# A change to a kernel

A Trainium2 kernel in raw Bass. Each change is traced through the code before it is run; then its result is given, and at the end why.

## The inputs

From the reference program:

~~~python
D_MODEL = 1024
BATCH = 1
SEQ = 256
DEPTH = 2
N_A = DEPTH // 2
N_B = DEPTH - N_A
D_FF = 2816
LRU_WIDTH = D_MODEL
LRU_BLOCKS = 4
LRU_BW = LRU_WIDTH // LRU_BLOCKS
CONV_W = 4
LRU_C = 8.0
N_HEADS = 16
HEAD_DIM = 64
D_ATTN = N_HEADS * HEAD_DIM
Q_BLOCK = 128
EPS = 1e-6
GRID_W = 64
CTX_LEN = 256
FOUR_GROUPS = 4
FOUR_GC = D_MODEL // 8
FOUR_WIDTH = FOUR_GROUPS * FOUR_GC
NA_HEADS = 8
NA_HEAD_DIM = D_MODEL // 16
NA_WIDTH = NA_HEADS * NA_HEAD_DIM
NA_WIN_ROWS = 8
NA_WIN_COLS = 16
POOL_SIZES = (2, 4, 8, 16)
POOL_GC = D_MODEL // len(POOL_SIZES)
MLP_HIDDEN = 4 * D_MODEL
N_MOD = 6
RMS_EPS = 1e-6
N_EVEN = (DEPTH + 1) // 2
N_ODD = DEPTH // 2
_drawn_inputs = setup_inputs
def setup_inputs(seed=0):
    out = dict(first_inputs(seed))
    for name, value in second_inputs(seed + 1).items():
        if name != "x":
            out[name + "_2"] = value
    return out
def setup_inputs(seed=0):
    import zlib
    import numpy as np
    out = dict(_drawn_inputs(seed))
    spreads = {}
    factors = {'ffn1_norm': 8.0,
     'mix_norm': 4.568,
     'a_b_r': 8.0,
     'a_b_i': 8.0,
     'kv_norm': 5.112,
     'k_norm': 8.0,
     'q_norm': 8.0,
     'ffn2_norm': 8.0,
     'norm1_g_2': 7.466,
     'norm2_g_2': 14.7,
     'q_norm_g_2': 24.853,
     'k_norm_g_2': 8.0,
     'rpb_2': 64.0,
     'pool_scale_2': 28.168}
    for name, (base, spread) in spreads.items():
        noise = np.random.default_rng([zlib.crc32(name.encode()), seed]).standard_normal(out[name].shape)
        drawn = base * np.exp(spread * noise) if base else spread * noise
        out[name] = __import__('jax').numpy.asarray(drawn.astype(out[name].dtype))
    for name, factor in factors.items():
        out[name] = (out[name] * factor).astype(out[name].dtype)
    return out
~~~

## The kernel

This version passes the check below. Parts that the changes do not touch are left out, as marked.

~~~python
from contextlib import ExitStack
import numpy as np
from concourse import bass, mybir
F32 = mybir.dt.float32
F32R = mybir.dt.float32r
ALU = mybir.AluOpType
ACT = mybir.ActivationFunctionType
AX_X = mybir.AxisListType.X
P = 128
D = 1024
T = 256
NC = D // P
FF = 2816
FFS = FF // P
MLP = 4096
MLS = MLP // P // 2
# ... lines 17 to 28 left out
HOME = {"ffn0": range(0, 4), "ffn1": range(4, 8), "ffn2": range(8, 13), "ffn3": range(13, 18), "mlp0": range(18, 22),
        "mlp1": range(22, 24)}
CTX_GROUPS = [[0, 1], [4, 5]]
MODS_AT = {"ffn0": [0] * 6 + [1] * 16, "ffn1": [0] * 6 + [1] * 16, "ffn2": [0] * 4 + [1, 1, 2, 1, 2, 1] + [1] * 12,
           "ffn3": [0] * 4 + [1, 1, 2, 1, 2, 1] + [1] * 12, "mlp0": [0] * 6 + [2] * 8 + [0] * 2, "mlp1": [0] * 6 + [1] * 8 + [0] * 2}
# ... lines 34 to 46 left out
PHASES = [("ffn0", 0), ("rec", 8), ("gates", 12), ("wout", 8), ("ffn1", 0),
          ("k", 8), ("v", 8), ("ffn2", 0), ("q", 8), ("wo", 8), ("ffn3", 0),
          ("k2", 4), ("f2", 4), ("q2", 4), ("v2", 4), ("four", 2), ("woe", 8), ("mlp0", 0), ("pool", 2), ("mlp1", 0)]
# ... lines 50 to 54 left out
UNITS = _n
# ... lines 56 to 94 left out
OPS = {n: i for i, n in enumerate("ffn0 mix0 y ffn1 kv ffn2 mix1 att ffn3 even mixed mlp0 pool mlp1".split())}
ACC = {n: i for i, n in enumerate("ffn0 rec gate wout ffn1 k v ffn2 q wo ffn3 k2 fq2 v2 woe mlp0 pool mlp1".split())}
RD = {n: i for i, n in enumerate("ffn0 rec gate wout ffn1 k v ffn2 wo ffn3 k2 fq2 v2 woe mlp0 pool mlp1".split())}
# ... lines 98 to 112 left out
TOKENS = MLS - 2
# ... lines 114 to 120 left out
TURN_AT = {"ffn0": 0, "ffn1": 1, "ffn2": 2, "ffn3": 3, "mlp0": 4, "mlp1": 5}
FF_TOKENS = FFS - 3
STEPS = {"ffn0": 0, "ffn1": FFS, "ffn2": 2 * FFS, "ffn3": 3 * FFS, "mlp0": 4 * FFS, "mlp1": 4 * FFS + MLS}
class Signals:
    def __init__(self, sem):
# ... lines 126 to 140 left out
        self.acc_ready = sem("acc_ready")
        self.acc_read = sem("acc_read")
# ... lines 143 to 150 left out
        self.up_scaled = sem("up_scaled")
# ... lines 152 to 265 left out
def build(nc, stream, x_in, ctx_in, small, consts, late, poolmat, tab, out):
    with ExitStack() as es:
# ... lines 268 to 273 left out
        hid_hi_t = sb("hid_hi", 2 * 512, F32R)
        hid_lo_t = sb("hid_lo", 2 * 512, F32R)
# ... lines 276 to 286 left out
        psum = es.enter_context(nc.psum_tensor("psum", [P, 8, 512], F32))
# ... lines 288 to 296 left out
        tok_home = {"ffn0": buf[2][:, :].rearrange("p (k t) -> p k t", k=4), "ffn1": buf[2][:, :].rearrange("p (k t) -> p k t", k=4), "ffn2": buf[3][:, :].rearrange("p (k t) -> p k t", k=4), "ffn3": buf[2][:, :].rearrange("p (k t) -> p k t", k=4),
                    "mlp0": buf[1][:, :].rearrange("p (k t) -> p k t", k=4), "mlp1": buf[1][:, :].rearrange("p (k t) -> p k t", k=4)}
        ps_hi, ps_lo = (pool_sh[:, 2 * NC * n:2 * NC * (n + 1)].rearrange("p (k t) -> p k t", k=NC) for n in range(2))
        ps_hif = pool_sh[:, 0:2 * NC].bitcast(F32).rearrange("p (k t) -> p k t", k=NC)
        hid_hi = hid_hi_t[:, :].rearrange("p (s t) -> p s t", s=2)
        hid_lo = hid_lo_t[:, :].rearrange("p (s t) -> p s t", s=2)
# ... lines 303 to 309 left out
        zeros = hid_hi[:, 0, :]
# ... lines 311 to 333 left out
        def part(l, n, k=None, c=0):
            if k is None:
                return mod[:, l, NC * n:NC * (n + 1), c]
            return mod[:, l, NC * n + k, c:c + 1]
# ... lines 338 to 343 left out
        def bank2(b):
            return psum[:, b, :].rearrange("p (k t) -> p k t", k=2)
# ... lines 346 to 349 left out
        S = Signals(sem)
# ... lines 351 to 373 left out
        def _(pool):
# ... lines 375 to 404 left out
            for n, name in enumerate(NORMS):
                if name == "ffn0":
                    sum_groups("ffn0")
                if name == "ctx":
                    pool.wait_ge(S.acc_ready, 4 * ACC["wout"] + 4)
                    pool.dma_start(buf[3][:, :], ctx_in).then_inc(S.ctx_in, 16)
                    sum_groups("ffn1")
                if name == "woe":
                    sum_groups("ffn2")
                    sum_groups("ffn3")
                    pool.wait_ge(S.acc_ready, 4 * ACC["ffn3"] + 4)
# ... lines 416 to 425 left out
            sum_groups("mlp1")
        @block.scalar
        def _(act):
# ... lines 429 to 443 left out
            def pump_to(last):
                while nxt[0] <= min(last, UNITS - 1):
                    split_hi(nxt[0])
                    nxt[0] += 1
            def pump_one(last):
                if nxt[0] <= min(last, UNITS - 1):
                    split_hi(nxt[0])
                    nxt[0] += 1
            def x_updated(name, b):
# ... lines 453 to 455 left out
                else:
                    act.wait_ge(S.acc_read, 4 * RD[name] + b + 1)
# ... lines 458 to 490 left out
            def swiglu(name):
                c0, h0 = AT[name], STEPS[name]
                def hidden(j, ahead=0, early=0):
# ... lines 494 to 500 left out
                    act.wait_ge(S.up_scaled, h0 + j + 1)
# ... lines 502 to 514 left out
            def context_hi(k):
                act.wait_ge(S.ctx_full, k + 1)
                sc.activation(u_hi[:, k, T:2 * T], ck(buf[3])[:, k, :], ACT.Identity, bias=part(0, 0, k, 1))\
                  .then_inc(S.ctx_hi, 1)
            def shift_operand(l):
                sc.activation(m_hi[:, :, T:TS], part(l, 3).unsqueeze(2).broadcast_to([P, NC, 2]), ACT.Copy)\
# ... lines 521 to 528 left out
            def sqrelu(name):
                c0, h0, m = AT[name], STEPS[name], int(name == "mlp1")
                assert nxt[0] == c0 + AHEAD + 2
                last = min(end_of(name) + 4, UNITS)
                def pumped(j):
                    return min(unit_at(name, "up", j + 1) + 1 + RING + int(MODS_AT[name][j + 1] > 0), last - 1 - 2 * (j == MLS - 2)) if j + 1 < MLS else last - 1
                def relu(j):
                    act.wait_ge(S.up_scaled, h0 + j + 1)
# ... lines 537 to 545 left out
                def hi(j):
# ... lines 547 to 549 left out
                    sc.activation(hid_hi[:, j % 2, :], h32, ACT.Copy).then_inc(S.hid_hi_ready, 1)
                def both_hi(k):
                    act.wait_ge(S.both_full, NC * m + k + 1)
                    sc.activation(m_both[:, k, 0:T], ck(buf[3])[:, k, :], ACT.Identity, bias=part(m, 3, k)).then_inc(S.both_hi, 1)
                relu(0)
                relu(1)
                hi(0)
                pump_to(c0 + RING - 1)
                relu(2)
                hi(1)
                pump_to(c0 + 9)
                hi(2)
                pump_to(pumped(2))
                for j in range(3, MLS):
                    (relu if j < WIDE else copy_sums)(j)
                    if j < MLS - 2:
                        pump_one(pumped(j))
                    hi(j)
                    if j == MLS - 2:
# ... lines 569 to 574 left out
                    if name == "mlp0" and j == 8:
                        sc.activation(ps_hi, part(1, 0).unsqueeze(2).broadcast_to([P, NC, 2]), ACT.Copy)\
# ... lines 577 to 600 left out
            for b in range(4):
                act.wait_ge(S.acc_read, 4 * RD["rec"] + b + 1)
# ... lines 603 to 610 left out
            def r_gate(n):
# ... lines 612 to 614 left out
                for k in (2 * n, 2 * n + 1):
                    sc.activation(r[:, k, :], bank2(n)[:, k % 2, :], ACT.Tanh, bias=ty("brh", k), scale=0.5).then_inc(S.r_read, 1)
            def i_gate(n):
                act.wait_ge(S.i_ready, n + 1)
                for k in (2 * n, 2 * n + 1):
                    sc.activation(ig[:, k, :], bank2(n)[:, k % 2, :], ACT.Tanh, bias=ty("bih", k), scale=0.5).then_inc(S.i_read, 1)
# ... lines 621 to 633 left out
            def gelu(b):
                act.wait_ge(S.acc_read, 4 * RD["gate"] + b + 1)
# ... lines 636 to 688 left out
            for b in range(4):
                act.wait_ge(S.acc_ready, 4 * ACC["k"] + b + 1)
# ... lines 691 to 708 left out
            def q_squares(h):
                for tt in range(2):
                    act.wait_ge(S.acc_ready, 4 * ACC["q"] + 2 * h + tt + 1)
# ... lines 712 to 776 left out
            normed_operand(0, lambda k: part(0, 0, k))
            pump_to(AT["q2"] + 1)
            act.wait_ge(S.ms_psum, NRM["ffn3"] + 1)
            for j in range(4):
                act.wait_ge(S.acc_ready, 4 * ACC["k2"] + j + 1)
# ... lines 782 to 790 left out
            for tt in range(2):
                act.wait_ge(S.acc_ready, 4 * ACC["fq2"] + tt + 1)
# ... lines 793 to 800 left out
            def mixed_hi(g):
# ... lines 802 to 804 left out
                sc.activation(hid_hi[:, g % 2, 0:T], psum[:, 6, 0:T], ACT.Copy).then_inc(S.mixed_hi, 1)
# ... lines 806 to 810 left out
            for b in range(2):
                act.wait_ge(S.acc_read, 4 * RD["fq2"] + 2 * b + 2)
# ... lines 813 to 844 left out
            def na_hi(m):
                act.wait_ge(S.na_o, m + 1)
                sc.activation(u_hi[:, 4 + m, 0:T], bank2(7)[:, m % 2, :], ACT.Copy).then_inc(S.operand_hi, 1)
            na_exp(0)
            na_exp(1)
            for kt in range(2):
                act.wait_ge(S.acc_ready, 4 * ACC["v2"] + kt + 1)
# ... lines 852 to 864 left out
            act.wait_ge(S.acc_ready, 4 * ACC["woe"] + 1)
# ... lines 866 to 871 left out
            pump_to(AT["mlp1"] + 2)
            sc.preload_act_table_set("sqrt_and_others")
            act.wait_ge(S.mod_biased, 1)
            pump_to(AT["mlp1"] + 3)
            for b in range(4):
                mlp_hi("mlp0", "H1", b)
                if b == 0:
                    shift_operand(1)
                sc.activation(buf[4][:, half(b)], x_t[:, half(b)], ACT.Square).then_inc(S.tok_sq, 1)
            pump_to(AT["mlp1"] + 4)
            def copy_shift(h):
                act.wait_ge(S.shift_rows, h + 1)
                sc.activation(buf[1][:, half(h)], psum[:, 2 + h, :], ACT.Copy).then_inc(S.shift_copied, 1)
            copy_shift(0)
            act.wait_ge(S.tok_ms, 1)
            sc.activation(ty("tok", 2, 2), ty("tok", 0, 2), ACT.Sqrt).then_inc(S.tok_root, 1)
            copy_shift(1)
            mlp_hi("pool", "H2", 0)
            for b in range(4):
                if b < 3:
                    mlp_hi("pool", "H2", b + 1)
                square(NRM["pool"], x_t, b)
            pump_to(AT["mlp1"] + AHEAD + 1)
# ... lines 895 to 902 stand in the diff
            nxt = [0]
            chain = [0]
            def link(ins):
                chain[0] += 1
                ins.then_inc(S.dve_chain, 1)
                dve.wait_ge(S.dve_chain, chain[0])
            def split_lo(c):
                if c in MOD_UNIT:
                    modulate(c, *MOD_UNIT[c])
                    return
                u = slice((c % RING) * UNIT, (c % RING + 1) * UNIT)
                if c in WHOLE:
                    dve.wait_ge(raw_landed[c % RING // 2], 16 * (c // RING + 1))
                    ve.tensor_copy(whole[c - WHOLE[0]], raw[:, u]).then_inc(S.lo_ready, 1)
                    return
                dve.wait_ge(S.hi_ready, SPLIT[c])
                ve.tensor_tensor(w_lo[:, u], raw[:, u], w_hi[:, u].bitcast(F32), ALU.subtract).then_inc(S.lo_ready, 1)
            macs = [0]
            def accumulate(acc, w, k, which):
                c = ty("cond", 2 * k + which)
                if k == 0:
                    return ve.tensor_scalar(acc, w, c, None, ALU.mult)
                return ve.scalar_tensor_tensor(acc, w, c, acc, ALU.mult, ALU.add)
# ... lines 926 to 954 left out
            def pump_to(last):
                while nxt[0] <= min(last, UNITS - 1):
                    split_lo(nxt[0])
                    nxt[0] += 1
            def pump_one(last):
                if nxt[0] <= min(last, UNITS - 1):
                    split_lo(nxt[0])
                    nxt[0] += 1
            def acc_ready(name, b):
                dve.wait_ge(S.acc_ready, 4 * ACC[name] + b + 1)
# ... lines 965 to 979 left out
            def update_x(name, coef=None, banks=range(4)):
                for b in banks:
                    acc_ready(name, b)
                    if coef is None or isinstance(coef, float):
                        ins = ve.scalar_tensor_tensor(x_t[:, half(b)], psum[:, b, :], coef or 1.0, x_t[:, half(b)],
                                                      ALU.mult, ALU.add)
                    else:
                        for k in (2 * b, 2 * b + 1):
                            ins = ve.scalar_tensor_tensor(x[:, k, :], bank2(b)[:, k % 2, :], coef(k), x[:, k, :],
                                                          ALU.mult, ALU.add)
                    ins.then_inc(S.acc_read, 1)
            def gain_operand_lo(op, gain, first=0, end=NC):
                for k in range(first, end):
# ... lines 993 to 1002 left out
            def update_and_operand(name, op, gain, coef, t0=0):
                for b in range(5):
                    if b < 4:
                        acc_ready(name, b)
                        ve.scalar_tensor_tensor(x_t[:, half(b)], psum[:, b, :], coef, x_t[:, half(b)],
                                                ALU.mult, ALU.add).then_inc(S.acc_read, 1)
# ... lines 1009 to 1015 left out
            def update_first(name, op, gain, coef, t0=0):
                def update(b):
                    acc_ready(name, b)
                    ve.scalar_tensor_tensor(x_t[:, half(b)], psum[:, b, :], coef, x_t[:, half(b)], ALU.mult, ALU.add)\
                      .then_inc(S.acc_read, 1)
# ... lines 1021 to 1034 left out
            def shift_operand(l):
                dve.wait_ge(S.shift_hi, l + 1)
                ve.tensor_tensor(m_lo[:, :, T:TS], part(l, 3).unsqueeze(2).broadcast_to([P, NC, 2]),
# ... lines 1038 to 1069 left out
            def swiglu(name):
                c0, h0 = AT[name], STEPS[name]
                def hidden(j, between=0):
                    dve.wait_ge(S.up_ready, h0 + j + 1)
                    b, both = UP_BANK[j], t2.rearrange("p (k t) -> p k t", k=2)
                    if j < PLAIN:
                        ve.tensor_tensor(both, bank2(b), over2(rstd[:, :]), ALU.mult).then_inc(S.up_scaled, 1)
                    else:
# ... lines 1078 to 1081 left out
                        ve.tensor_tensor(both, both, over2(rstd[:, :]), ALU.mult).then_inc(S.up_scaled, 1)
# ... lines 1083 to 1100 left out
            def context_operand(k):
# ... lines 1102 to 1105 left out
                if k:
                    dve.wait_ge(S.ctx_hi, k)
                    ve.scalar_tensor_tensor(u_lo(k - 1, T), cx[:, k - 1, :], part(0, 0, k - 1, 1),
                                            u_hif[:, k - 1, T:2 * T], ALU.add, ALU.subtract).then_inc(S.ctx_lo, 1)
            def add_bias(l, at, end, c=0):
                link(ve.tensor_tensor(mod[:, l, at:end, c], mod[:, l, at:end, c],
                                      prm[:, COL["bmod"] + 48 * l + at:COL["bmod"] + 48 * l + end], ALU.add))
            def modulation_in(last):
                dve.wait_ge(S.mod_in, 16 * (last + 1))
            def scale_gain(dst, l, n, gain, c=0):
                link(ve.scalar_tensor_tensor(ty(dst, n=NC), part(l, n, c=c), 1.0, col(gain, n=NC), ALU.add, ALU.mult))
            def sqrelu(name):
                c0, h0, m = AT[name], STEPS[name], int(name == "mlp1")
                gain = "H2" if m else "G2"
                assert nxt[0] == c0 + (AHEAD + 2 if name == "mlp0" else AHEAD)
                last = min(end_of(name) + 4, UNITS)
                def pumped(j):
                    return min(unit_at(name, "up", j + 1) + 1 + RING, last - 1 - 2 * (j == MLS - 2)) if j + 1 < MLS else last - 1
                def scaled(j, dst, shift, bank):
                    dve.wait_ge(S.up_ready, h0 + j + 1)
                    ve.tensor_copy(ty(shift, n=2).unsqueeze(2), psum[:, bank:bank + 2, T:T + 1])
                    ve.tensor_tensor(dst.rearrange("p (k t) -> p k t", k=2), psum[:, bank:bank + 2, 0:T],
                                     over2(rstd[:, :]), ALU.mult).then_inc(S.up_scaled, 1)
                def added(j):
                    bank = 4 + 2 * (j % 2)
                    dve.wait_ge(S.up_copied, 4 * (FFS - PLAIN) + m * (MLS - WIDE) + j - WIDE + 1)
                    ve.tensor_tensor(t2.rearrange("p (k t) -> p k t", k=2), psum[:, bank:bank + 2, 0:T], mlp_sums, ALU.add)\
                      .then_inc(S.up_scaled, 1)
                def squared(j):
# ... lines 1135 to 1140 left out
                    else:
                        dve.wait_ge(S.up_scaled, h0 + j + 1)
                        ve.scalar_tensor_tensor(h32, t2, 0.0, t2, ALU.max, ALU.mult).then_inc(S.hid_f32, 1)
                def low(j):
                    dve.wait_ge(S.hid_hi_ready, h0 + j + 1)
                    ve.tensor_tensor(hid_lo[:, j % 2, :], h32, hid_hif[:, j % 2, :], ALU.subtract).then_inc(S.hid_ready, 1)
# ... lines 1147 to 1149 left out
                def both_lo(k):
                    dve.wait_ge(S.both_hi, NC * m + k + 1)
                    ve.scalar_tensor_tensor(m_both[:, k, T:2 * T], v[:, k, :], part(m, 3, k), m_bothf[:, k, 0:T], ALU.add, ALU.subtract)\
# ... lines 1153 to 1168 left out
                for j in range(3, MLS):
# ... lines 1170 to 1173 left out
                    if 3 < j < MLS - 2:
                        pump_one(pumped(j))
                    squared(j)
                    if 3 < j < MLS - 2:
# ... lines 1178 to 1185 left out
                    if m and j == MLS - 1:
                        modulation_in(HOME["mlp1"][-1])
                        add_bias(1, 40, 48)
                    pump_to(pumped(j))
                    if name == "mlp0" and j == 9:
                        dve.wait_ge(S.pool_shift_hi, 1)
                        ve.tensor_tensor(ps_lo, part(1, 0).unsqueeze(2).broadcast_to([P, NC, 2]), ps_hif, ALU.subtract).then_inc(S.pool_shift_lo, 1)
# ... lines 1193 to 1214 left out
            for b in range(4):
                acc_ready("rec", b)
                ve.tensor_tensor(pad[:, 2 * b:2 * b + 2, CONV - 1:], bank2(b), over2(rstd[:, :]), ALU.mult)\
                  .then_inc(S.acc_read, 1)
# ... lines 1219 to 1247 left out
            def read_gate(b):
                acc_ready("gate", b)
                ve.tensor_tensor(ck(buf[1])[:, 2 * b:2 * b + 2, :], bank2(4 + b), over2(rstd[:, :]), ALU.mult)\
                  .then_inc(S.acc_read, 1)
# ... lines 1252 to 1309 left out
            ve.scalar_tensor_tensor(ty("Gc", n=NC), part(0, 1, c=1), 1.0, col("n1_0", n=NC), ALU.add, ALU.mult)\
# ... lines 1311 to 1331 left out
            for b in range(4):
                ve.tensor_tensor(by_heads(buf[0][:, half(b)]), by_heads(psum[:, b, :]),
                                 ty("ky", 8 * b, 8).unsqueeze(2).broadcast_to([P, 8, HD]), ALU.mult).then_inc(S.acc_read, 1)
            pump_to(AT["ffn2"] + AHEAD - 1)
            for b in range(4):
                acc_ready("v", b)
                ve.tensor_scalar(buf[2][:, half(b)], psum[:, 4 + b, :], ty("kcol", b // 2), None, ALU.mult).then_inc(S.acc_read, 1)
# ... lines 1339 to 1392 left out
            def weight_argument(g):
                dve.wait_ge(S.cum_ready, g + 1)
                z = by_head(z_slots[g % 4])
                ve.tensor_tensor(z[:, :, 0:T], z[:, :, 0:T], bank2(4), ALU.subtract)
                ve.tensor_tensor(z[:, :, T:STICK], z[:, :, T:STICK], bank2(5)[:, 0, :].rearrange("p (h c) -> p h c", h=2),
# ... lines 1398 to 1433 left out
            update_x("ffn3", 0.5)
# ... lines 1435 to 1439 left out
            normed_operand("even", lambda k: ty("G1", k), lambda k: part(0, 0, k))
            scale_gain("G2", 0, 4, "n2_0")
            scale_gain("H1", 1, 1, "n1_1")
            link(ve.tensor_tensor(ty("Gp", n=NC), part(1, 2), col("pscale", n=NC), ALU.mult))
# ... lines 1444 to 1454 left out
            for j in range(4):
                ve.tensor_tensor(by_heads(buf[4][:, half(j)]), by_heads(psum[:, 4 + j, :]),
                                 ty("ky", 8 * j, 8).unsqueeze(2).broadcast_to([P, 8, HD]), ALU.mult).then_inc(S.acc_read, 1)
# ... lines 1458 to 1467 left out
            for b in range(2):
                acc_ready("fq2", 2 + b)
                ve.tensor_copy(buf[0][:, half(2 + b)], psum[:, 2 + b, :]).then_inc(S.acc_read, 2)
            pump_to(AT["woe"])
            def mixed_lo(g):
                dve.wait_ge(S.mixed_hi, g + 1)
                ve.tensor_tensor(hid_lo[:, g % 2, 0:T], psum[:, 6, 0:T], hid_hif[:, g % 2, 0:T], ALU.subtract)\
# ... lines 1475 to 1501 left out
            def na_scores(i):
# ... lines 1503 to 1511 left out
                ve.tensor_tensor_reduce(na_slots[i % 4].rearrange("p (k t) -> p k t", k=2), bank2(4 + hh), bias,
# ... lines 1513 to 1519 left out
            def na_lo(m):
                dve.wait_ge(S.operand_hi, NC * OPS["mixed"] + 4 + m + 1)
                ve.tensor_tensor(u_lo(4 + m), bank2(7)[:, m % 2, :], u_hif[:, 4 + m, 0:T],
# ... lines 1523 to 1525 left out
            for p in range(8):
                na_normalise(2 * p)
                na_normalise(2 * p + 1)
                if p == 0:
                    for kt in range(2, 4):
                        acc_ready("v2", kt)
                        ve.tensor_copy(buf[3][:, half(kt)], psum[:, kt, :]).then_inc(S.acc_read, 2)
# ... lines 1533 to 1543 left out
            for b in range(5):
                if b < 4:
                    update_x("woe", lambda k: part(0, 2, k), [b])
# ... lines 1547 to 1556 left out
            pump_to(AT["mlp1"] + 3)
# ... lines 1558 to 1563 left out
            for b in range(5):
                if b < 4:
                    update_x("mlp0", lambda k: part(0, 5, k), [b])
# ... lines 1567 to 1580 left out
            def scale_z(g):
                dve.wait_ge(S.shift_copied, g // 2 + 1)
                for qt in range(2):
                    ins = ve.scalar_tensor_tensor(ck(buf[3])[:, 2 * g + qt, :], bank2(4 + g)[:, qt, :], tok_scale[:, qt:qt + 1],
                                                  buf[1][:, g * T:(g + 1) * T], ALU.mult, ALU.add)
                ins.then_inc(S.z_scaled, 1)
            def pool_x(g):
                update_x("pool", lambda k: ty("Gp", k), [g])
            scale_z(0)
            scale_z(1)
            scale_z(2)
            pool_x(0)
            mlp_operand("mlp1", "H2", 0)
            pool_x(1)
            scale_z(3)
            mlp_operand("mlp1", "H2", 1)
            pool_x(2)
            mlp_operand("mlp1", "H2", 2)
            pool_x(3)
            add_squares("pool", 0)
            add_squares("pool", 1)
            mlp_operand("mlp1", "H2", 3)
            add_squares("pool", 2)
            add_squares("pool", 3)
# ... lines 1605 to 1611 stand in the diff
            def unit_ready(c, i=0):
                pe.wait_ge(S.lo_ready, RING * i + c + 1)
            def operand(name, k):
                pe.wait_ge(S.operand_ready, NC * OPS[name] + k + 1)
            def read(name, b):
                pe.wait_ge(S.acc_read, 4 * RD[name] + b + 1)
            def norm_sum(name):
                n = NRM[name]
                if name in PE_SUMS:
                    for k in range(NC):
                        pe.wait_ge(S.sq_ready, 4 * n + k // 2 + 1)
                        ins = te.matmul(psum[:, NORM_BANK.get(name, 7), 0:T], ones, buf[4][:, k * T:(k + 1) * T], start=k == 0,
                                        stop=k == NC - 1)
                    ins.then_inc(S.ms_psum, 1)
                    return
                if name in POOL_SUMS:
                    pe.wait_ge(S.ctx_ssq, 1)
                else:
                    pe.wait_ge(S.ssq_ready, DVE_SUMS[name] + 1)
                if n == 0:
                    pe.wait_ge(S.consts_in, 16)
                if name == "ctx":
                    pe.wait_ge(S.k_out, 4)
                te.matmul(psum[:, NORM_BANK.get(name, 7), 0:T], ones, buf[4][:, 0:T], start=True, stop=True)\
                  .then_inc(S.ms_psum, 1)
            def product(dst, c, at, hi, lo, first, last, begins=None):
                w = slice((c % RING) * UNIT + at, (c % RING) * UNIT + at + P)
                ins = te.matmul(dst, w_hi[:, w], hi, start=first, stop=False, skip_group_check=True)
                done = int(begun[0] != c) if begins is None else begins
                if done:
                    ins.then_inc(S.unit_used, done)
                    begun[0] = c
                te.matmul(dst, w_hi[:, w], lo, start=False, stop=False, skip_group_check=True)
                return te.matmul(dst, w_lo[:, w], hi, start=False, stop=last, skip_group_check=True)
            begun = [-1]
            def all_k(c, i, dst, w=T):
                unit_ready(c, i)
                for k in range(NC):
                    hi, lo = (u_hi[:, k, 0:T], u_lo(k)) if w == T else (m_hi[:, k, 0:w], m_lo[:, k, 0:w])
                    ins = product(dst, c, k * P, hi, lo, k == 0, k == NC - 1)
                return ins
            def second_unit(c, dst):
                at = (c % RING) * UNIT
                pe.wait_ge(S.hi_ready, SPLIT[c])
                for k in range(NC):
                    w = slice(at + k * P, at + (k + 1) * P)
                    ins = te.matmul(dst, w_hi[:, w], u_hi[:, k, 0:T], start=k == 0, stop=False, skip_group_check=True)
# ... lines 1659 to 1661 left out
                    te.matmul(dst, w_hi[:, w], u_lo(k), start=False, stop=False, skip_group_check=True)
                unit_ready(c)
                for k in range(NC):
                    ins = te.matmul(dst, w_lo[:, at + k * P:at + (k + 1) * P], u_hi[:, k, 0:T], start=False, stop=k == NC - 1,
                                    skip_group_check=True)
                return ins
            def by_chunk(c, op, dsts, done, w=T, shared=True, between=None):
                unit_ready(c + len(dsts) - 1)
                for k in range(NC):
                    operand(op, k)
                    hi, lo = (u_hi[:, k, 0:T], u_lo(k)) if w == T else (m_hi[:, k, 0:w], m_lo[:, k, 0:w])
                    for s in range(len(dsts)):
                        ins = product(dsts[s], c + s, k * P, hi, lo,
# ... lines 1675 to 1681 left out
            def one_k(c, i, hi, lo, b0, first, last, free=None):
                unit_ready(c, i)
                for n in range(NC):
                    if free and n % 2 == 0:
                        free(n // 2)
                    ins = product(bank2(b0 + n // 2)[:, n % 2, :], c, n * P, hi, lo, first and n % 2 == 0, last)
                    if last and n % 2:
                        ins.then_inc(S.acc_ready, 1)
                return ins
            def project(name, op, b0, free=None, hooks={}, first=0, end=NC, unit0=None):
                for k in range(first, end):
                    operand(op, k)
                    one_k((AT[name] if unit0 is None else unit0) + k - first, 0, u_hi[:, k, 0:T], u_lo(k), b0, k == 0, k == NC - 1,
# ... lines 1695 to 1697 left out
            def diagonal_block(c, n, b0, t0, done, begins=None):
                if n % 2 == 0:
                    unit_ready(c)
                for kk in range(2):
                    for mo in range(2):
                        k = 2 * n + kk
                        ins = product(bank2(b0 + n)[:, mo, :], c, ((n % 2) * 4 + kk * 2 + mo) * P,
# ... lines 1705 to 1707 left out
            def up(c, i, j, bank, h0):
                if not isinstance(j, int) or j > 2:
                    pe.wait_ge(S.up_scaled, h0 + j - 1)
                all_k(c, i, bank2(bank)[:, 0, :])
                all_k(c + 1, i, bank2(bank)[:, 1, :]).then_inc(S.up_ready, 1)
            def wide_hi(c, i, bank, both=u_both):
                at = (c % RING) * UNIT
                pe.wait_ge(S.hi_ready, (RING - 2) * i + SPLIT[c])
                for k in range(NC):
                    ins = te.matmul(bank2(bank), w_hi[:, at + k * P:at + (k + 1) * P], both[:, k, :], start=k == 0, stop=False,
                                    skip_group_check=True)
# ... lines 1719 to 1721 left out
            def wide_lo(c, i, bank, at_half=1, hi=u_hi):
                at = (c % RING) * UNIT
                unit_ready(c, i)
                for k in range(NC):
                    ins = te.matmul(bank2(bank)[:, at_half, :], w_lo[:, at + k * P:at + (k + 1) * P], hi[:, k, 0:T], start=False,
                                    stop=k == NC - 1, skip_group_check=True)
                    if k == 0:
                        first = ins
                return first, ins
            def wide_up(c, i, j, bank, h0, a0):
                if not isinstance(j, int) or j > PLAIN + 1:
                    pe.wait_ge(S.up_added, a0 + j - PLAIN - 1)
                else:
                    pe.wait_ge(S.up_scaled, h0 + j - 1)
                wide_hi(c, i, bank).then_inc(S.unit_used, 1)
                wide_hi(c + 1, i, bank + 1)
                wide_lo(c, i, bank)
                first, last = wide_lo(c + 1, i, bank + 1)
                first.then_inc(S.unit_used, 1)
                last.then_inc(S.up_ready, 1)
                begun[0] = c + 1
            def token_products(b, c, hi, lo, first, last, begins):
                w = slice((c % RING) * UNIT + (b % 2) * 512, (c % RING) * UNIT + (b % 2 + 1) * 512)
                t = slice((b // 2) * P, (b // 2 + 1) * P)
                ins = te.matmul(psum[:, b, :], hi[:, t], w_hi[:, w], start=first, stop=False, skip_group_check=True)
                if begins:
                    ins.then_inc(S.unit_used, 1)
                te.matmul(psum[:, b, :], lo[:, t], w_hi[:, w], start=False, stop=False, skip_group_check=True)
# ... lines 1750 to 1760 stand in the diff
                    pe.wait_ge(S.hid_ready, h0 + j + 1)
                    one_k(c, i, ff_hi[:, slot, :], ff_lo[:, slot, :], 0, False, last)
                def down_tokens(j, slot, c, i=0, first=False, last=False):
                    pe.wait_ge(S.hid_ready, h0 + j + 1)
                    unit_ready(c, i)
                    for b in TURN_ORDER:
                        ins = token_products(b, c, ff_hi[:, slot, :], ff_lo[:, slot, :], first, last, b == 0)
                        if last:
                            ins.then_inc(S.tok_sums, 1)
                    begun[0] = c
                first = [bank2(UP_BANK[j])[:, n, :] for j in range(2) for n in range(2)]
                if name == "ffn0":
                    by_chunk(c0, name, first[:1], S.up_ready)
                    second_unit(c0 + 1, first[1]).then_inc(S.up_ready, 1)
                    up(c0 + 2, 0, 1, UP_BANK[1], h0)
                else:
                    by_chunk(c0, name, first, S.up_ready)
                norm_sum(norm)
                free()
                up(unit_at(name, "up", 2), 0, 2, UP_BANK[2], h0)
                up(unit_at(name, "up", 3), 0, 2, UP_BANK[3], h0)
                pe.wait_ge(S.ms_ready, NRM[norm] + 1)
# ... lines 1783 to 1792 left out
                for j in range(FFS - 4, FFS):
                    wide_up(unit_at(name, "up", j), 0, j, UP_BANK[j], h0, a0)
                    if j < FFS - 1:
                        down_tokens(j - 2, (j - 2) % 4, unit_at(name, "down", j - 2), last=j - 2 == FF_TOKENS - 1)
# ... lines 1797 to 1799 left out
                down(FFS - 1, (FFS - 1) % 4, end_of(name) - 1, last=True)
            def sqrelu(name, norm, between=None):
                c0, h0, m = AT[name], STEPS[name], int(name == "mlp1")
                def up_pair(j):
                    c, bank = unit_at(name, "up", j), 4 + 2 * (j % 2) if j != 2 else 2
                    if j > 2:
                        pe.wait_ge(S.up_scaled, h0 + max(j - 1, 3))
# ... lines 1807 to 1815 left out
                        begun[0] = c + 1
                        return
                    all_k(c, 0, psum[:, bank, 0:TS], w=TS)
                    all_k(c + 1, 0, psum[:, bank + 1, 0:TS], w=TS).then_inc(S.up_ready, 1)
                def down_tokens(j):
                    c, par = unit_at(name, "down", j), j % 2
                    pe.wait_ge(S.hid_ready, h0 + j + 1)
                    halves = [(hid_hi[:, par, n * T:(n + 1) * T], hid_lo[:, par, n * T:(n + 1) * T]) for n in range(2)]
                    if j < TOKENS - 1:
                        for n in range(2):
                            unit_ready(c + n)
                            for b in range(4):
                                if j == 0 and n == 0:
                                    third_read(b)
                                ins = token_products(b, c + n, *halves[n], j == 0 and n == 0, False, b == 0)
                        if j == 0:
                            ins.then_inc(S.first_down, 1)
                    else:
                        unit_ready(c + 1)
                        for b in TURN_ORDER:
                            token_products(b, c, *halves[0], False, False, b == 0)
                            token_products(b, c + 1, *halves[1], False, True, b == 3).then_inc(S.tok_sums, 1)
                    begun[0] = c + 1
# ... lines 1839 to 1847 stand in the diff
                pe.wait_ge(S.shift_lo, 1 if name == "mlp0" else 2)
                by_chunk(c0, name, [psum[:, 4 + n, 0:TS] for n in range(3)], S.up_ready, TS, False, between)
                norm_sum(norm)
                all_k(c0 + 3, 0, psum[:, 7, 0:TS], w=TS).then_inc(S.up_ready, 1)
                up_pair(2)
                pe.wait_ge(S.ms_ready, NRM[norm] + 1)
                down_tokens(0)
                down_tokens(1)
                for j in range(3, MLS - 1):
                    up_pair(j)
                    down_tokens(j - 1)
                up_pair(MLS - 1)
                turn_tokens(name)
                down(TOKENS)
                down(MLS - 1, last=True)
            def busy(count):
                for _ in range(count):
                    te.matmul(psum[:, 0, :], zeros[:, 0:P], zeros, start=True, stop=True, skip_group_check=True)
            pe.wait_ge(S.zeros_set, 1)
            busy(18)
            pe.wait_ge(S.x_front_in, 16)
            busy(4)
            swiglu("ffn0", "start")
            project("rec", "mix0", 0, lambda b: read("ffn0", b), hooks={2: lambda: norm_sum("ffn0")})
            pe.wait_ge(S.ms_ready, NRM["ffn0"] + 1)
            def gate_chunk(k, done):
                unit_ready(GATE_UNITS[k])
                for n in range(NC):
                    ins = product(bank2(4 + n // 2)[:, n % 2, :], GATE_UNITS[k], n * P, u_hi[:, k, 0:T], u_lo(k),
                                  k == 0 and n % 2 == 0, k == NC - 1, begins=done * (n == 0))
                    if k == NC - 1 and n % 2:
                        ins.then_inc(S.acc_ready, 1)
# ... lines 1880 to 1900 left out
            unit_ready(GATE_UNITS[7])
            for n in range(NC):
                for k in (6, 7):
                    ins = product(bank2(4 + n // 2)[:, n % 2, :], GATE_UNITS[k], n * P, u_hi[:, k, 0:T], u_lo(k),
                                  False, k == NC - 1, begins=int(n == (0 if k == 6 else NC - 1)))
                if n % 2:
                    ins.then_inc(S.acc_ready, 1)
# ... lines 1908 to 1910 left out
            for k, c in enumerate(WHOLE):
                unit_ready(c)
                for n in range(NC):
                    ins = te.matmul(bank2(n // 2)[:, n % 2, :], whole[k][:, n * P:(n + 1) * P], ck(buf[1])[:, k, :],
                                    start=k == 0 and n % 2 == 0, stop=False, skip_group_check=True)
            project("wout", "y", 0, first=2, unit0=AT["wout"] + 2)
            swiglu("ffn1", "wout")
            def token_product(dst, c, at, k, tt, first, last, t0=0):
# ... lines 1919 to 1924 left out
                return te.matmul(dst, u_lo(k, t.start, t.stop), w_hi[:, w], start=False, stop=last)
            def project_tokens(name, b0, free, hooks):
                for k in range(NC):
                    operand("kv", k)
                    unit_ready(AT[name] + k)
                    for b in range(4):
# ... lines 1931 to 1933 left out
                        if k == NC - 1:
                            ins.then_inc(S.acc_ready, 1)
                    if k in hooks:
                        hooks[k]()
            def scale_columns():
                pe.wait_ge(S.kv_scale, 1)
                for m, src in enumerate((rstd[:, 0:P], rstd[:, P:T], ms[:, 0:P], ms[:, P:T])):
                    ins = te.matmul(psum[:, 7, KCOL + 2 * m:KCOL + 2 * m + 2], src, ident[:, 0:2], start=m == 0, stop=True,
                                    skip_group_check=True)
# ... lines 1943 to 1956 left out
            def q_unit(u, kks=(0, 1)):
                h, c = u // 4, AT["q"] + u
                unit_ready(c)
                for k in (2 * (u % 4) + kk for kk in kks):
                    operand("mix1", k)
                    for tt in range(2):
                        ins = token_product(psum[:, 2 * h + tt, :], c, (k % 2) * 512, k, tt, k == 0, k == NC - 1)
                        if k == NC - 1:
                            ins.then_inc(S.acc_ready, 1)
# ... lines 1966 to 1978 left out
            for tt in range(2):
                ins = te.matmul(psum[:, 7, KCOL + 2 * tt:KCOL + 2 * tt + 2], eps_ms[:, tt * P:(tt + 1) * P], ident[:, 0:2],
                                start=tt == 0, stop=True, skip_group_check=True)
# ... lines 1982 to 1999 left out
            def sums_after(g):
# ... lines 2001 to 2004 left out
                te.matmul(bank2(4), tri, s[:, :, 0:T], start=True, stop=False, skip_group_check=True)
                te.matmul(bank2(4)[:, :, P:T], ones, s[:, :, T:STICK], start=False, stop=True, skip_group_check=True)
                if g:
                    operand("att", g - 1)
                te.matmul(psum[:, 5, 0:T].rearrange("p (h c) -> p h c", h=2), tri, s[:, :, T:STICK], start=True, stop=True,
                          skip_group_check=True).then_inc(S.cum_ready, 1)
            def attend(g):
                pe.wait_ge(S.w_ready, g + 1)
                for part_, (v0, at, end) in enumerate(((0, 0, T), (D, T, STICK))):
                    for h in range(2):
                        p0, f = HD * h, (2 * g + h) * HD
                        w = z_slots[g % 4][:, h * STICK + at:h * STICK + end]
                        ins = te.matmul(psum[p0:p0 + HD, 5, T + part_ * P:2 * T], buf[2][:, v0 + f:v0 + f + HD], w,
                                        start=part_ == 0, stop=part_ == 1, skip_group_check=True)
                ins.then_inc(S.o_ready, 1)
            def out_products(k, blocks):
                c = AT["wo"] + k
                unit_ready(c)
                for n in blocks:
                    ins = product(bank2(n // 2)[:, n % 2, :], c, n * P, u_hi[:, k, 0:T], u_lo(k),
                                  k == 0 and n % 2 == 0, k == NC - 1)
                    if k == NC - 1 and n % 2:
                        ins.then_inc(S.acc_ready, 1)
# ... lines 2028 to 2054 left out
            unit_ready(AT["k2"] + 3)
            for tt in range(2):
# ... lines 2057 to 2064 left out
                ins.then_inc(S.acc_ready, 1)
            for k in range(NC):
                operand("even", k)
                for tt in range(2):
                    ins = token_product(psum[:, 6 + tt, :], AT["k2"] + k // 2, (k % 2) * 512, k, tt, k == 0, k == NC - 1)
                    if k == NC - 1:
                        ins.then_inc(S.acc_ready, 1)
# ... lines 2072 to 2108 left out
            def group_product(g):
# ... lines 2110 to 2113 left out
                unit_ready(c)
                product(psum[:, 7, 0:T], c, (g % 2) * P, hid_hi[:, g % 2, 0:T], hid_lo[:, g % 2, 0:T], True, True, begins=0)\
# ... lines 2116 to 2129 left out
            for k in range(NC):
                c = AT["f2"] + k // 2
                if k % 2 == 0:
                    unit_ready(c)
                for tt in range(2):
                    ins = token_product(psum[:, tt, :], c, (k % 2) * 512, k, tt, k == 0, k == NC - 1)
                    if k == NC - 1:
                        ins.then_inc(S.acc_ready, 1)
                if k == 5:
                    turn_keys2()
            for k in range(NC):
                c = AT["q2"] + k // 2
                if k % 2 == 0:
                    unit_ready(c)
                for tt in range(2):
                    ins = token_product(psum[:, 2 + tt, :], c, (k % 2) * 512, k, tt, k == 0, k == NC - 1)
                    if k == NC - 1:
                        ins.then_inc(S.acc_ready, 1)
# ... lines 2148 to 2150 left out
            for k in range(NC):
                c = AT["v2"] + k // 2
                if k % 2 == 0:
                    unit_ready(c)
                for tt in range(4):
# ... lines 2156 to 2158 left out
                    if k == NC - 1:
                        ins.then_inc(S.acc_ready, 1)
# ... lines 2161 to 2191 left out
            def na_attend(m):
# ... lines 2193 to 2195 left out
                for kt in range(4):
                    for hh in range(2):
                        p0, f = HD * hh, (2 * m + hh) * HD
                        w = pt[hh].rearrange("p (k q) -> p k q", k=4)
                        ins = te.matmul(bank2(7)[p0:p0 + HD, m % 2, :], vt[:, kt, f:f + HD], w[:, kt, :],
                                        start=kt == 0, stop=kt == 3, skip_group_check=True)
                ins.then_inc(S.na_o, 1)
            def mix_products(k, blocks):
                operand("mixed", k)
                c = AT["woe"] + k
                unit_ready(c)
                for n in blocks:
# ... lines 2208 to 2212 left out
                    ins = product(bank2(n // 2)[:, n % 2, :], c, n * P, u_hi[:, k, 0:T], u_lo(k),
                                  k == 0 and n % 2 == 0, k == NC - 1, begins=3 if k == 0 and n == 0 else None)
                    if k == NC - 1 and n % 2:
                        ins.then_inc(S.acc_ready, 1)
# ... lines 2217 to 2230 left out
            def pool_block(dst, g, at, hi, lo, first):
                c = AT["pool"] + g // 2
                w = slice((c % RING) * UNIT + ((g % 2) * 4 + at * 2) * P, (c % RING) * UNIT + ((g % 2) * 4 + at * 2 + 2) * P)
                ins = te.matmul(dst, hi, w_hi[:, w], start=first, stop=False, skip_group_check=True)
                te.matmul(dst, lo, w_hi[:, w], start=False, stop=False, skip_group_check=True)
                return ins, te.matmul(dst, hi, w_lo[:, w], start=False, stop=at == 1, skip_group_check=True)
            def pool_channels(g, halves=(0, 1)):
                if g % 2 == 0:
                    unit_ready(AT["pool"] + g // 2)
                for kk in halves:
                    k = 2 * g + kk
                    operand("pool", k)
                    for qt in range(2):
                        t = slice(qt * P, (qt + 1) * P)
                        ins, _ = pool_block(bank2(4 + g)[:, qt, :], g, kk, m_hi[:, k, t], m_lo[:, k, t], kk == 0 and qt == 0)
                        if g == 0 and kk == 0 and qt == 0:
                            ins.then_inc(S.unit_used, 1)
            def pool_shift(g):
                for kk in range(2):
                    k = 2 * g + kk
                    hi, lo = (u[:, k, 0:1].broadcast_to([P, P]) for u in (ps_hi, ps_lo))
                    ins, end = pool_block(bank2(2 + g // 2)[:, g % 2, :], g, kk, hi, lo, kk == 0 and g % 2 == 0)
                    if g == 2 and kk == 0:
                        ins.then_inc(S.unit_used, 1)
                if g % 2:
                    end.then_inc(S.shift_rows, 1)
            def token_sums():
                pe.wait_ge(S.tok_ssq, 1)
                for qt in range(2):
                    ins = te.matmul(psum[:, 0, 2 * qt:2 * qt + 2], buf[4][:, qt * P:(qt + 1) * P], ones[:, 0:2], start=qt == 0, stop=True,
                                    skip_group_check=True)
                ins.then_inc(S.tok_psum, 1)
            def pool_tokens(g):
# ... lines 2264 to 2267 left out
                for mo in range(2):
                    for qt in range(2):
                        lo, hi = (P - reach, T) if qt else (0, P + reach)
                        ins = te.matmul(bank2(g)[:, mo, lo:hi], ck(buf[3])[:, 2 * g + qt, mo * P:(mo + 1) * P],
                                        buf[2][:, (4 * qt + g) * T + lo:(4 * qt + g) * T + hi],
                                        start=mo == 0 and qt == 0, stop=qt == 1, skip_group_check=True)
                ins.then_inc(S.acc_ready, 1)
# ... lines 2275 to 2289 left out
            sqrelu("mlp1", "pool", lambda: pool_tokens(3))
def weight_stream(w):
# ... lines 2292 to 2310 left out
    for m, name in enumerate(["mlp0", "mlp1"]):
        u1, u2 = n_out(w["w_mlp1_2"][m]), k_in(w["w_mlp2_2"][m])
        for j in range(MLS):
# ... lines 2314 to 2353 left out
def shape_constants():
# ... lines 2355 to 2374 left out
    for g in range(4):
        w = 2 << g
        lo, hi = np.clip(t - w // 2, 0, T), np.clip(t + w - w // 2, 0, T)
        inside = (t[:, None] >= lo[None, :]) & (t[:, None] < hi[None, :])
        pools[:, g] = np.where(inside, 1.0 / (hi - lo)[None, :], 0.0) - np.eye(T)
# ... lines 2380 to 2409 left out
~~~

## The check

Each version is built for the chip and then run in the instruction-level simulator with its race detector on. The run must end, and the outputs must be finite and agree with the reference within bounds. A version can fail by a data race, a semaphore race, a deadlock, NaN or inf, wrong values, a read of memory that it has not written, or a refusal by the build. The simulator fills memory that was never written with NaN and refuses most reads of bytes that still belong to an earlier tile.

## Change 1, to the kernel above

~~~diff
--- before.py
+++ after.py
@@ -895,8 +895,10 @@
             root("pool")
             sqrelu("mlp1")
             for b in range(4):
-                act.wait_ge(S.acc_read, 4 * RD["mlp1"] + b + 1)
+                act.wait_ge(S.acc_read, 4 * RD["mlp1"] + 2 * b + 2)
                 act.dma_start(out[:, half(b)], x_t[:, half(b)]).then_inc(S.out_done, 16)
+        def sum_of(name, n):
+            return bank2(4)[:, 0, :] if name == "mlp1" and n == 0 else bank2(n // 2)[:, n % 2, :]
         @block.vector
         def _(dve):
             ve = nc.vector
@@ -1605,7 +1607,10 @@
             pump_to(AT["mlp1"] + 5)
             rms("pool")
             sqrelu("mlp1")
-            update_x("mlp1", lambda k: part(1, 5, k))
+            for k in range(NC):
+                acc_ready("mlp1", k // 2 + 1 if k else 0)
+                ve.scalar_tensor_tensor(x[:, k, :], sum_of("mlp1", k), part(1, 5, k), x[:, k, :], ALU.mult, ALU.add)\
+                  .then_inc(S.acc_read, 1)
         @block.tensor
         def _(pe):
             te = nc.tensor
@@ -1750,11 +1755,13 @@
                 return te.matmul(psum[:, b, :], hi[:, t], w_lo[:, w], start=False, stop=last, skip_group_check=True)
             def turn_tokens(name):
                 pe.wait_ge(S.sums_copied, 4 * TURN_AT[name] + 4)
+                if name == "mlp1":
+                    pe.wait_ge(S.up_scaled, STEPS[name] + MLS - 1)
                 for n in range(NC):
                     for tt in range(2):
-                        te.matmul(bank2(n // 2)[:, n % 2, tt * P:(tt + 1) * P],
+                        te.matmul(sum_of(name, n)[:, tt * P:(tt + 1) * P],
                                   tok_home[name][:, 2 * tt + n // 4, (n % 4) * P:(n % 4 + 1) * P], ident, is_transpose=True,
-                                  start=n % 2 == 0 and tt == 0, stop=False, skip_group_check=True)
+                                  start=(n % 2 == 0 or name == "mlp1" and n == 1) and tt == 0, stop=False, skip_group_check=True)
             def swiglu(name, norm, free=lambda: None):
                 c0, h0, a0 = AT[name], STEPS[name], FFN_AT[name] * (FFS - PLAIN)
                 def down(j, slot, c, i=0, last=False):
@@ -1839,9 +1846,14 @@
                 def down(j, last=False):
                     c, par = unit_at(name, "down", j), j % 2
                     pe.wait_ge(S.hid_ready, h0 + j + 1)
-                    for n in range(2):
-                        one_k(c + n, 0, hid_hi[:, par, n * T:(n + 1) * T], hid_lo[:, par, n * T:(n + 1) * T], 0,
-                              False, last and n == 1)
+                    for half_n in range(2):
+                        hi, lo = (h[:, par, half_n * T:(half_n + 1) * T] for h in (hid_hi, hid_lo))
+                        end = last and half_n == 1
+                        unit_ready(c + half_n)
+                        for n in range(NC):
+                            ins = product(sum_of(name, n), c + half_n, n * P, hi, lo, False, end)
+                            if end and (n % 2 or n == 0 and name == "mlp1"):
+                                ins.then_inc(S.acc_ready, 1)
                 def third_read(b):
                     if b == 2:
                         pe.wait_ge(S.up_scaled, h0 + 3)
~~~

### Trace

1. The hunks in diff order.
 - ACT, end of `sqrelu("mlp1")`: the output waits become `4 * RD["mlp1"] + 2 * b + 2` on `acc_read`. A helper `sum_of(name, n)` is added at build scope; it places chunk 0 of mlp1 in PSUM bank 4, columns 0:256.
 - DVE: `update_x("mlp1", ...)` becomes a loop over 8 chunks, with waits on `acc_ready` and one `acc_read` increment per chunk.
 - PE `turn_tokens`: an extra wait on `up_scaled` for mlp1, destinations through `sum_of`, and a changed start flag.
 - PE `down` inside `sqrelu`: `one_k` is written out in place, with destinations through `sum_of` and a fifth `acc_ready` increment for mlp1.

2. Name and scope. `sum_of` stands between the scalar and vector blocks at the level of `bank2`, so it is defined before the vector and tensor functions that call it, and the scalar block does not use it. `bank2(4)[:, 0, :]` is [128, 256] F32, the same shape as `bank2(n // 2)[:, n % 2, :]`. It is a matmul destination within one 2 KiB bank and a single PSUM input for DVE, legal on both engines. In `down`, `hi, lo = (h[:, par, ...] for h in (hid_hi, hid_lo))` unpacks a two-element generator, and `n` is now only the inner chunk index.

3. Who owns bank 4 before the transposes? In `up_pair`, `bank = 4 + 2 * (j % 2) if j != 2 else 2`. MLS is 4096/128/2 = 16. Pair 12 uses banks 4 and 5, 13 uses 6 and 7, 14 uses 4 and 5, 15 uses 6 and 7. PE issues up_pair(14), down_tokens(13), up_pair(15), then `turn_tokens`. The last user of bank 4 is therefore pair 14.
 - Its DVE reader is `scaled` or `added`; each ends in one `then_inc(S.up_scaled, 1)`. With h0 = STEPS["mlp1"], pair j brings the count to h0 + j + 1, as `act.wait_ge(S.up_scaled, h0 + j + 1)` confirms. Pair 14 gives h0 + 15.
 - The new wait is `STEPS[name] + MLS - 1` = h0 + 15, exactly pair 14's read.
 - Does ACT still read bank 4 through `copy_sums`? `added` waits for `up_copied` of the same j before it reads, so the ACT copy of pair 14 finishes before that `up_scaled` increment. The order reaches PE through DVE.
 The first write into bank 4 is ordered behind both readers.

4. Does that wait create a cycle? Between `turn_tokens` and its next wait PE only issues transposes, which carry no increment. It then meets `down(14)`, which waits `hid_ready >= h0 + 15`. That count needs hid_lo of step 14, which needs h32 of 14, hence t2 from pair 14's `up_scaled`. PE already had to reach that point with no signal from itself in between, so the new wait asks for something the next wait already implied. The pumps before it can only need `unit_used` signals that PE gives before `turn_tokens`. The cycle question closes.

5. Can pair 15 collide with the new bank? DVE reads `psum[:, bank:bank + 2, 0:T]` with bank = 6, so banks 6 and 7. PE is then writing bank 4 and banks 0 to 3. The Trainium skill's PSUM page says distinct banks may be accessed at the same time, and that a conflict needs the same bank and quadrant. These are distinct.

6. Start flags and written-bits.
 - n=0: tt=0 has start, clearing bank 4's bits; tt=1 has no start and lands on cleared columns 128:256, so it overwrites.
 - n=1, in bank 0's second half: the old code relied on n=0 to clear bank 0, and n=0 has moved. The new term `name == "mlp1" and n == 1` sets start at tt=0, so bank 0 is cleared and tt=1 overwrites.
 - n=2: start in bank 1; n=3: no start, columns clear, overwrites. n=7 behaves likewise in bank 3.
 Without the n=1 term the token sums' set bits in bank 0 would remain; the line is present. The PSUM page states that an fp32 transpose sets the bit on its outputs, so the later products with start False add. Token sums in banks 0 to 3 were copied out first: `sums_copied` is awaited at 4*5 + 4 = 24.
 For the other names n=1 keeps start False, and `sum_of` returns the old destination.

7. `down` against `one_k`. The old call per half did `unit_ready(c + n, 0)`, eight products with first False, and `acc_ready` after odd n when last. The new one does `unit_ready(c + half_n)`, eight `product(sum_of(name, n), c + half_n, n * P, hi, lo, False, end)`, and the same increments. `begins` stays None, so `unit_used` is posted once per unit through `begun`. For mlp0 the increments are still 4. For mlp1 they fall after n = 0, 1, 3, 5, 7: five, only when `end`, in j=15's second half.

8. Counts on `acc_ready`, base A = 4*ACC["mlp1"]; mlp1 is the last entry, so no later phase counts upon it. DVE waits for A + b + 1 with b = `k // 2 + 1 if k else 0`:
 - k=0: A+1, after n=0.
 - k=1: A+2, after n=1.
 - k=2 and 3: A+3, after n=3.
 - k=4 and 5: A+4, after n=5.
 - k=6 and 7: A+5, after n=7.
 Is any bank read while PE still writes it? For k=0 DVE reads bank 4 while PE works on bank 0, and bank 4 gets nothing after its last n=0 product. For k=1, bank 0 holds only n=1, complete. For k=2, bank 1 has both halves complete. The tensor engine page gives matmul completion in program order, and each increment hangs on the chunk's third matmul. All increments come from PE alone.

9. Counts on `acc_read`, base R = 4*RD["mlp1"], last entry. The eight DVE increments give R+1 to R+8. ACT waits R+2, R+4, R+6, R+8 for `half(b)`, chunks 2b and 2b+1. At R+2 chunks 0 and 1 are in place; at R+8 chunks 6 and 7 are. The old waits of R + b + 1 would have released the DMA early, but they were replaced. DVE completes in order on its strict FIFO, and it is the only incrementer in this phase.

10. Values. The update uses `sum_of("mlp1", k)`, `part(1, 5, k)` and `x[:, k, :]` with mult then add, the operands `update_x` formed with `bank2(b)[:, k % 2, :]`. `part(1, 5)` covers columns 40 to 47, finished by the linked `add_bias(1, 40, 48)` at j = 15, before the loop. Chunk 0 collects its transposes and both halves of steps 14 and 15 in bank 4, so no term is left behind in bank 0.

11. Weighing. No fault followed from any step. The riskiest access is the first transpose into bank 4, closed by `pe.wait_ge(S.up_scaled, STEPS[name] + MLS - 1)`; next is chunk 1's start in bank 0, closed by the added flag term. Lines 1807 to 1815 and the body of `copy_sums` are left out, which leaves a small residue. The forecast is that the version passes.

Verdict before the run: it passes the check (chance of passing: 93 in 100).

### Result

The version passed the check.

## Why change 1 passed

A near version failed with a data race:

~~~text
PsumBankConflict: PSUM bank conflict (core 0): DVE READ(psum) and the earlier PE WRITE(psum) both use PSUM bank 1, partitions 0-31, and nothing orders them: the earlier instruction is PE instruction #8551 and engine DVE is only synchronized with PE instructions through #8545.
Prior Instruction I-15882 :  PE Matmult out=[dt.float32@psum_set+768:[[4096, 128], [1, 256]]] in=[dt.float32r@hid_hi_set+768:[[1024, 128], [1, 256]], dt.float32r@w_lo_set+7552:[[8192, 128], [1, 128]]] start_tensor_calc=False stop_tensor_calc=True tile_size=(128, 128) tile_position=(0, 0)  update:S[acc_ready]++1
[cut]
~~~

From that version to this one:

~~~diff
--- before.py
+++ after.py
@@ -1609,5 +1609,5 @@
             sqrelu("mlp1")
             for k in range(NC):
-                acc_ready("mlp1", (k + 1) // 2)
+                acc_ready("mlp1", k // 2 + 1 if k else 0)
                 ve.scalar_tensor_tensor(x[:, k, :], sum_of("mlp1", k), part(1, 5, k), x[:, k, :], ALU.mult, ALU.add)\
                   .then_inc(S.acc_read, 1)
~~~

The riskiest place is DVE's per-chunk wait. `down` posts `acc_ready` for mlp1 after n = 0, 1, 3, 5, 7. With base `4 * ACC["mlp1"]`, chunks 2b and 2b+1 share bank b (chunk 0 excepted), so a bank is free only after its odd chunk.

The passing line `acc_ready("mlp1", k // 2 + 1 if k else 0)` waits for base +1 at k=0, +2 at k=1, +3 at k=2 and 3, +4 at 4 and 5, +5 at 6 and 7.

The near version's `(k + 1) // 2` gives the same at odd k and at 0, but at k=2 only +2, the increment after n=1. DVE could then read chunk 2 while PE still wrote bank 1. The message shows this: a DVE read of bank 1 against PE #8551, whose output `psum_set+768` with 256 elements is the second half of bank 1, chunk 3, and which itself carries `acc_ready`++. DVE was synchronized only through #8545; the six matmuls #8546 to #8551 are two `product` calls, those of chunks 2 and 3, so #8545 is chunk 1's last.

The deciding rule is the PSUM page's: two engines may not access one bank and quadrant at once, even at different columns. The message applies it.

Bank 4 is kept by `pe.wait_ge(S.up_scaled, STEPS[name] + MLS - 1)`, and bank 0's bits by the start term for n == 1.

On a chip. No chip run of this version is shown, and a pass in the simulator leaves that open.

The trace in hindsight. Step 8 decided it: its table of waits, +3 for chunks 2 and 3, is exactly what the near version lacked at k=2. Steps 3 and 6 close the bank 4 reuse and the start flags; the recount gives h0 + 15 and 24 as stated. Step 3 leans partly on the left-out `copy_sums` body and lines of `up_pair`, step 4 on left-out pump lines; the pass settles those doubts for the simulator's check.

To carry over. When a PSUM reader is released chunk by chunk, tabulate each wait against the increment that follows the last write into the whole bank, not merely into the chunk's own columns.
